# A change to a kernel

A Trainium2 kernel in Tile. Each change is traced through the code before it is run; then its result is given, and at the end why.

## The inputs

From the reference program:

~~~python
D_MODEL = 2048
BATCH = 1
SEQ = 256
DEPTH = 1
EPS = 1e-6
N_BRANCH = 3
BRANCH_WIDTH = D_MODEL // 4
SGU_GROUPS = 8
SGU_GROUP_DIM = BRANCH_WIDTH // SGU_GROUPS
SGU_CHUNK = 128
MOBA_HEADS = 8
MOBA_HEAD_DIM = BRANCH_WIDTH // MOBA_HEADS
MOBA_BLOCK = 256
MOBA_TOPK = 3
MOBA_QBLOCK = 64
POOL_WINDOWS = (2, 4, 8, 16)
POOL_GROUPS = 4
POOL_GROUP_DIM = BRANCH_WIDTH // POOL_GROUPS
IN_SPLIT_POINTS = tuple(BRANCH_WIDTH * i for i in range(1, 7))
IN_WIDTH = 6 * BRANCH_WIDTH + N_BRANCH * D_MODEL
D_FF = 11 * D_MODEL // 4
CONV_WIDTH = 3
N_MOD = 6
kernel_name = "hybrid_sgu_moba_pool_block"
_first_inputs = setup_inputs
_narrow_inputs = setup_inputs
~~~

The reference program's inputs, by name, type and shape:

~~~text
x: float32 [1, 256, 2048]
c: float32 [1, 2048]
g_pre_mix: float32 [1, 2048]
g_post_mix: float32 [1, 2048]
g_pre_ffn: float32 [1, 2048]
g_post_ffn: float32 [1, 2048]
w_ada: float32 [1, 2048, 12288]
b_ada: float32 [1, 12288]
w_in: float32 [1, 2048, 9216]
b_in: float32 [1, 9216]
sgu_norm_g: float32 [1, 512]
sgu_w: float32 [1, 8, 128, 128]
sgu_b: float32 [1, 8, 128]
pool_w: float32 [1, 4, 128, 128]
pool_scale: float32 [1, 512]
w_sgu_out: float32 [1, 512, 2048]
w_moba_out: float32 [1, 512, 2048]
w_pool_out: float32 [1, 512, 2048]
w_out: float32 [1, 2048, 2048]
w_up: float32 [1, 2048, 11264]
w_conv: float32 [1, 3, 11264]
b_conv: float32 [1, 11264]
w_down: float32 [1, 5632, 2048]
~~~

## The kernel

This version passes the check below.

~~~python
from collections import deque
from contextlib import ExitStack
import concourse.bass as bass
import concourse.tile as tile
from concourse import mybir
from concourse.masks import make_identity
from concourse._compat import with_exitstack
F32 = mybir.dt.float32
F32R = mybir.dt.float32r
AF = mybir.ActivationFunctionType
ALU = mybir.AluOpType
AX = mybir.AxisListType
P = 128
T = 256
D = 2048
KT = D // P
BW = 512
NH = 8
HD = 64
DFF = 11 * D // 4
NJ = DFF // BW
EPS = 1e-6
P4_BUFS = 24
RAW_BUFS = 4
HL_BUFS = 6
LOAD_AHEAD = 4
SPLIT_AHEAD = 2
SPLITS = (2, 2, 4, 4, 4)
GATES_PRE = (0, 1)
@with_exitstack
def kernel_body(
    ctx: ExitStack, tc: tile.TileContext,
    x, c, g_pre_mix, g_post_mix, g_pre_ffn, g_post_ffn, w_ada, b_ada, w_in, b_in,
    sgu_norm_g, sgu_w, sgu_b, pool_w, pool_scale, w_sgu_out, w_moba_out, w_pool_out,
    w_out, w_up, w_conv, b_conv, w_down, out,
):
    nc = tc.nc
    x, out = x[0], out[0]
    w_ada, w_in, w_out, w_up, w_down = w_ada[0], w_in[0], w_out[0], w_up[0], w_down[0]
    w_branch = (w_sgu_out[0], w_moba_out[0], w_pool_out[0])
    cp = ctx.enter_context(tc.tile_pool(name="cp", bufs=1))
    pp4 = ctx.enter_context(tc.tile_pool(name="p4", bufs=P4_BUFS))
    raws = ctx.enter_context(tc.tile_pool(name="raws", bufs=RAW_BUFS))
    hls = ctx.enter_context(tc.tile_pool(name="hls", bufs=HL_BUFS))
    accs = ctx.enter_context(tc.tile_pool(name="accs", bufs=4))
    ps_acc = ctx.enter_context(tc.tile_pool(name="ps_acc", bufs=3, space=bass.MemoryType.PSUM))
    ps_misc = ctx.enter_context(tc.tile_pool(name="ps_misc", bufs=2, space=bass.MemoryType.PSUM))
    def p4(name, shape=(4, 256), dt=F32):
        return pp4.tile([P, *shape], dt, name=name, tag="p4")
    def acc_ps(name):
        return ps_acc.tile([P, 4, 256], F32, name=name, tag="acc")
    def misc_ps(name):
        return ps_misc.tile([P, 512], F32, name=name, tag="misc")
    def row512(name):
        return accs.tile([P, 512], F32, name=name, tag="row")
    def bcast(src, off, n):
        return bass.AP(tensor=src.tensor, offset=src.offset + off, ap=[[0, P], [1, n]])
    def rows(src, off, n):
        return bass.AP(tensor=src.tensor, offset=src.offset + off, ap=[[P, n], [1, P]])
    crow = cp.tile([16, P], F32, name="crow")
    nc.sync.dma_start(crow, rows(c, 0, 16))
    xq = {}
    def load_x(q, eng):
        xq[q] = p4(f"x{q}", (2, 512))
        eng.dma_start(xq[q], x[:, q * 512:(q + 1) * 512].rearrange("(a p) n -> p a n", p=P))
    for q in range(4):
        load_x(q, nc.sync)
    t1 = cp.tile([108, P], F32, name="t1")
    t2 = cp.tile([96, P], F32, name="t2")
    nc.scalar.dma_start(t2, rows(b_ada, 0, 96))
    nc.scalar.dma_start(t1[0:16], rows(g_pre_mix, 0, 16))
    nc.scalar.dma_start(t1[16:32], rows(g_pre_ffn, 0, 16))
    nc.scalar.dma_start(t1[32:104], rows(b_in, 0, 72))
    nc.scalar.dma_start(t1[104:108], rows(pool_scale, 0, 4))
    ident = cp.tile([P, P], F32, name="ident")
    make_identity(nc, ident)
    ones = cp.tile([P, P], F32, name="ones")
    nc.vector.memset(ones, 1.0)
    inv32 = cp.tile([P, 1], F32, name="inv32")
    nc.vector.memset(inv32, 1.0 / 32.0)
    eps = cp.tile([P, 1], F32, name="eps")
    nc.vector.memset(eps, EPS)
    crow_s = cp.tile([16, P], F32, name="crow_s")
    nc.scalar.activation(crow_s, crow, AF.Silu)
    cond = cp.tile([P, 16], F32, name="cond")
    pt = misc_ps("pt_c")
    nc.tensor.transpose(pt[:, :16], crow_s, ident[:16, :16])
    nc.vector.tensor_copy(cond, pt[:, :16])
    condrep = cp.tile([P, 16, 32], F32, name="condrep")
    nc.vector.tensor_copy(condrep, cond[:, :, None].to_broadcast([P, 16, 32]))
    cols = cp.tile([P, 108], F32, name="cols")
    bada = cp.tile([P, 96], F32, name="bada")
    gpm, gpf, bin_c, psc = cols[:, 0:16], cols[:, 16:32], cols[:, 32:104], cols[:, 104:108]
    bq = cp.tile([P, 4], F32, name="bq")
    def load_cols():
        pt = misc_ps("pt_t1")
        nc.tensor.transpose(pt[:, :108], t1, ident[:108, :108])
        nc.vector.tensor_copy(cols, pt[:, :108])
        pt = misc_ps("pt_t2")
        nc.tensor.transpose(pt[:, :96], t2, ident[:96, :96])
        nc.vector.tensor_copy(bada, pt[:, :96])
        nc.vector.tensor_scalar(bq, bin_c[:, 8:12], 0.125, None, op0=ALU.mult)
    dist = cp.tile([P, 384], F32, name="dist")
    nc.gpsimd.iota(dist[:, 0:128], pattern=[[-1, 128]], base=0, channel_multiplier=1,
                   allow_small_or_imprecise_dtypes=True)
    nc.gpsimd.iota(dist[:, 128:384], pattern=[[-1, 256]], base=128, channel_multiplier=1,
                   allow_small_or_imprecise_dtypes=True)
    nc.gpsimd.affine_select(out=dist[:, 0:128], in_=dist[:, 0:128], pattern=[[-1, 128]],
                            compare_op=ALU.is_ge, fill=1.0e30, base=0, channel_multiplier=1)
    nc.gpsimd.affine_select(out=dist[:, 128:384], in_=dist[:, 128:384], pattern=[[-1, 256]],
                            compare_op=ALU.is_ge, fill=1.0e30, base=128, channel_multiplier=1)
    rcnt = cp.tile([P, 4, 16], F32, name="rcnt")
    nc.gpsimd.iota(rcnt, pattern=[[0, 4], [1, 16]], base=1, channel_multiplier=0,
                   allow_small_or_imprecise_dtypes=True)
    for gi in range(4):
        nc.vector.tensor_scalar(rcnt[:, gi], rcnt[:, gi], float(2 ** (gi + 1)), None, op0=ALU.min)
    nc.vector.reciprocal(rcnt, rcnt)
    s1 = cp.tile([P, 16], F32, name="s1")
    sh1 = cp.tile([P, 16], F32, name="sh1")
    s2 = cp.tile([P, 16], F32, name="s2")
    sh2 = cp.tile([P, 16], F32, name="sh2")
    late = {}
    def load_mix_params():
        late["bvb"] = bvb = cp.tile([P, 2, 512], F32, name="bvb")
        nc.gpsimd.dma_start(bvb[:, 0], bcast(b_in, 512, 512))
        nc.gpsimd.dma_start(bvb[:, 1], bcast(b_in, 2048, 512))
        late["sng"] = sng = cp.tile([P, 512], F32, name="sng")
        nc.gpsimd.dma_start(sng, bcast(sgu_norm_g, 0, 512))
        late["poolw"] = poolw = cp.tile([P, 4, 128], F32, name="poolw")
        nc.gpsimd.dma_start(poolw, pool_w[0].rearrange("g c d -> c g d"))
        late["bsb"] = bsb = cp.tile([P, 4, 128], F32, name="bsb")
        for half in range(2):
            nc.gpsimd.dma_start(
                bsb[half * 64:half * 64 + 64],
                bass.AP(tensor=sgu_b.tensor, offset=sgu_b.offset + half * 128,
                        ap=[[0, 64], [256, 4], [1, 128]]))
    cv = cp.tile([P, 4, 88], F32, name="cv")
    def load_conv_params():
        for i in range(4):
            t3 = row512(f"t3_{i}")
            src = rows(w_conv, i * 2 * DFF, 88) if i < 3 else rows(b_conv, 0, 88)
            nc.gpsimd.dma_start(t3[:88, :128], src)
            late["t3", i] = t3
    def conv_param_cols():
        pt = misc_ps("pt_t3")
        for i in range(4):
            nc.tensor.transpose(pt[:, i * 88:i * 88 + 88], late["t3", i][:88, :128], ident[:88, :88])
        nc.vector.tensor_copy(cv, pt[:, :352].rearrange("p (a b) -> p a b", a=4))
    def rstd_from_sums(ss, name, n=D):
        r = cp.tile([P, 2], F32, name=name)
        nc.vector.tensor_reduce(r, ss, axis=AX.X, op=ALU.add)
        nc.scalar.activation(r, r, AF.Sqrt, bias=eps, scale=1.0 / n)
        nc.vector.reciprocal(r, r)
        return r
    def sum_squares(src, ss, q):
        for tt in range(2):
            junk = row512("junk")
            nc.scalar.activation(junk, src[:, tt], AF.Square, accum_out=ss[:, tt, q:q + 1])
    def diag_of(r, name):
        d = cp.tile([P, 2, P], F32, name=name, tag="diag")
        for tt in range(2):
            nc.vector.tensor_scalar(d[:, tt], ident, r[:, tt:tt + 1], None, op0=ALU.mult)
        return d
    def scaled_transpose(xq, d, kk, name):
        pt = misc_ps(name)
        for a in range(2):
            for tt in range(2):
                nc.tensor.matmul(pt[:, a * 256 + tt * 128:a * 256 + tt * 128 + 128],
                                 xq[:, tt, (kk + a) * 128:(kk + a + 1) * 128], d[:, tt],
                                 start=True, stop=True)
        return pt
    def split_act(dst_h, dst_l, src):
        nc.scalar.activation(dst_h, src, AF.Copy)
        nc.vector.tensor_tensor(dst_l, src, dst_h.bitcast(F32), op=ALU.subtract)
    def mm_b(ps, w, act, first, last):
        n = len(w)
        for i, (wh, wl) in enumerate(w):
            xh, xl = act(i)
            for nb in range(4):
                s = slice(nb * 128, nb * 128 + 128)
                st = first and i == 0 and nb % 2 == 0
                sp = last and i == n - 1
                nc.tensor.matmul(ps[:, nb], wh[:, s], xh, start=st, stop=False, skip_group_check=True)
                nc.tensor.matmul(ps[:, nb], wh[:, s], xl, start=False, stop=False, skip_group_check=True)
                nc.tensor.matmul(ps[:, nb], wl[:, s], xh, start=False, stop=sp, skip_group_check=True)
    def mm_a(ps, w, act, first, last):
        n = len(w)
        psv = ps.rearrange("p (a b) t -> p a (b t)", a=2)
        for i, (wh, wl) in enumerate(w):
            xh, xl = act(i)
            for tt in range(2):
                s = slice(tt * 128, tt * 128 + 128)
                st = first and i == 0
                sp = last and i == n - 1
                nc.tensor.matmul(psv[:, tt], xh[:, s], wh, start=st, stop=False)
                nc.tensor.matmul(psv[:, tt], xh[:, s], wl, start=False, stop=False)
                nc.tensor.matmul(psv[:, tt], xl[:, s], wh, start=False, stop=sp)
    items = []
    side = deque()
    pending = []
    def w_item(src, k0, nk, c0, *uses):
        w = 512 * len(uses)
        items.append(dict(kind="w", src=src[k0 * P:(k0 + nk) * P, c0:c0 + w], nk=nk, w=w, use=uses))
    def load(it):
        raw = raws.tile([P, 2048], F32, name="raw", tag="raw")
        v = raw[:, :it["nk"] * it["w"]].rearrange("p (k n) -> p k n", n=it["w"])
        nc.sync.dma_start(v, it["src"].rearrange("(k p) n -> p k n", p=P))
        it["raw"] = v
    def prep(it):
        if it["kind"] == "w":
            it["hl"] = []
            for u in range(it["w"] // 512):
                cs = slice(u * 512, u * 512 + 512)
                hl = []
                for k in range(0, it["nk"], 2):
                    n = min(2, it["nk"] - k)
                    h = hls.tile([P, 2, 512], F32R, name="wh", tag="wh")
                    l = hls.tile([P, 2, 512], F32R, name="wl", tag="wl")
                    nc.scalar.activation(h[:, :n], it["raw"][:, k:k + n, cs], AF.Copy)
                    nc.vector.tensor_tensor(l[:, :n], it["raw"][:, k:k + n, cs], h[:, :n].bitcast(F32),
                                            op=ALU.subtract)
                    hl += [(h[:, a], l[:, a]) for a in range(n)]
                it["hl"].append(hl)
        elif it["kind"] == "adad":
            it["use"](it["raw"])
    def fin_col(src, scale, sec, kt0, n):
        ps = misc_ps("fin")
        for i in range(n):
            nc.tensor.matmul(ps[:, i:i + 1], src[:, i * 128:i * 128 + 128], scale,
                             start=True, stop=True)
        b = bada[:, sec * 16 + kt0:sec * 16 + kt0 + n]
        if sec in (1, 4):
            dst, g = (s1, gpm) if sec == 1 else (s2, gpf)
            d = dst[:, kt0:kt0 + n]
            nc.vector.tensor_tensor(d, ps[:, :n], b, op=ALU.add)
            nc.vector.scalar_tensor_tensor(d, d, 1.0, g[:, kt0:kt0 + n], op0=ALU.add, op1=ALU.mult)
        else:
            d = (sh1 if sec == 0 else sh2)[:, kt0:kt0 + n]
            nc.vector.tensor_tensor(d, ps[:, :n], b, op=ALU.add)
    def ada_pe(sec, kt0, n):
        w = n * P
        kc = 16
        while kc * w > 2048:
            kc //= 2
        st = {}
        res = []
        for k0 in range(0, 16, kc):
            def use(raw, k0=k0):
                if k0 == 0:
                    st["ps"] = misc_ps("gemv")
                for kk in range(kc):
                    k = k0 + kk
                    q = k % 4
                    nc.tensor.matmul(st["ps"][q * 32:q * 32 + 32, :w], condrep[:, k], raw[:, kk],
                                     start=k < 4, stop=k >= 12)
                if k0 + kc == 16:
                    r = row512("grow")
                    nc.scalar.activation(r[:, :w], st["ps"][:, :w], AF.Copy)
                    fin_col(r, inv32, sec, kt0, n)
            c0 = sec * D + kt0 * P
            res.append(dict(kind="adap", src=w_ada[k0 * P:(k0 + kc) * P, c0:c0 + w], nk=kc, w=w, use=use))
        return res
    gtg = {}
    def ada_dve(sec, cb):
        st = {}
        res = []
        row = sec in (2, 5)
        for k0 in range(0, 16, 4):
            def use(raw, k0=k0):
                if k0 == 0:
                    st["a"], st["b"] = row512("acca"), row512("accb")
                    if row:
                        nc.vector.memset(st["a"], 0.0)
                        off = sec * D + cb * 512
                        nc.gpsimd.dma_start(st["a"][0:1], bass.AP(
                            tensor=b_ada.tensor, offset=b_ada.offset + off, ap=[[0, 1], [1, 512]]))
                for kk in range(4):
                    k = k0 + kk
                    a = st["b" if k % 2 == 0 else "a"]
                    sc = cond[:, k:k + 1]
                    if k == 0 or (k == 1 and not row):
                        nc.vector.tensor_scalar(a, raw[:, kk], sc, None, op0=ALU.mult)
                    else:
                        nc.vector.scalar_tensor_tensor(a, raw[:, kk], sc, a, op0=ALU.mult, op1=ALU.add)
                if k0 == 12:
                    a = st["a"]
                    nc.vector.tensor_tensor(a, a, st["b"], op=ALU.add)
                    def fin():
                        if row:
                            ps = misc_ps("gtrow")
                            nc.tensor.matmul(ps, ones, a, start=True, stop=True)
                            g = gtg[sec, cb // 2][:, cb % 2]
                            nc.vector.tensor_tensor(g, ps, g, op=ALU.mult)
                        else:
                            fin_col(a, ones[:, 0:1], sec, cb * 4, 4)
                    side.appendleft([fin])
            c0 = sec * D + cb * 512
            res.append(dict(kind="adad", src=w_ada[k0 * P:(k0 + 4) * P, c0:c0 + 512], nk=4, w=512, use=use))
        return res
    def load_gtg(sec):
        src = g_post_mix if sec == 2 else g_post_ffn
        for h in range(2):
            t = p4(f"gtg{sec}_{h}", (2, 512))
            nc.gpsimd.dma_start(t, bcast(src, h * 1024, 1024))
            gtg[sec, h] = t
    ss1 = cp.tile([P, 2, 4], F32, name="ss1")
    xn = {}
    def x_stats():
        for q in range(4):
            sum_squares(xq[q], ss1, q)
        r = rstd_from_sums(ss1, "r1")
        d = diag_of(r, "diag1")
        for q in range(4):
            xn[q] = p4(f"xn{q}")
            for a in range(2):
                pt = scaled_transpose(xq[q], d, a * 2, "ptx")
                nc.vector.tensor_copy(xn[q][:, a * 2:a * 2 + 2].rearrange("p a t -> p (a t)"), pt)
            del xq[q]
    hh, hl = {}, {}
    def make_h(kt0, n):
        q, o = kt0 // 4, kt0 % 4
        if o == 0:
            hh[q], hl[q] = p4(f"hh{q}", dt=F32R), p4(f"hl{q}", dt=F32R)
        v = xn[q][:, o:o + n]
        for i in range(n):
            k = kt0 + i
            nc.vector.tensor_scalar(v[:, i], v[:, i], s1[:, k:k + 1], sh1[:, k:k + 1],
                                    op0=ALU.mult, op1=ALU.add)
        split_act(hh[q][:, o:o + n], hl[q][:, o:o + n], v)
    def h_of(kt0):
        return lambda i: (hh[(kt0 + i) // 4][:, (kt0 + i) % 4], hl[(kt0 + i) // 4][:, (kt0 + i) % 4])
    part = {}
    gate = {}
    def bias4(dst, src, func, col0, scale=1.0, bias=None):
        for nb in range(4):
            b = bin_c[:, col0 + nb:col0 + nb + 1] if bias is None else bias[:, nb:nb + 1]
            nc.scalar.activation(dst[:, nb], src[:, nb], func, bias=b, scale=scale)
    def v2(t):
        return t.rearrange("p (a b) t -> p a (b t)", a=2)
    def fin_block(name):
        p = part[name]
        if name == "u":
            bias4(p, p, AF.Gelu_apprx_tanh, 0)
        elif name == "v":
            nc.vector.tensor_tensor(v2(p), v2(p), late["bvb"][:, 0:1].to_broadcast([P, 2, 512]), op=ALU.add)
            nc.scalar.activation(p, p, AF.Gelu_apprx_tanh)
        elif name == "q":
            bias4(p, p, AF.Identity, 8, scale=0.125, bias=bq)
        elif name == "k":
            bias4(p, p, AF.Identity, 12)
        elif name == "a":
            nc.vector.tensor_tensor(v2(p), v2(p), late["bvb"][:, 1:2].to_broadcast([P, 2, 512]), op=ALU.add)
        elif name == "z":
            bias4(p, p, AF.Identity, 20)
    def gate_name(b, j):
        return f"g{b}{j}"
    def block_cols(name):
        if name[0] == "g":
            return 3072 + int(name[1]) * D + int(name[2]) * 512
        return 512 * "uvqkaz".index(name)
    cur = {}
    def block_use(name, kt0, nk, final, full):
        first = full and kt0 == 0 or not full
        def use(hl_):
            if first:
                cur[name] = acc_ps("ps_" + name)
            ps = cur[name]
            last = final if full else True
            (mm_a if name in "va" else mm_b)(ps, hl_, h_of(kt0), first, last)
            if not last:
                return
            def evac():
                if full:
                    g = gate[name] = p4(name)
                    b, j = int(name[1]), int(name[2])
                    bias4(g, ps, AF.Sigmoid, 24 + b * 16 + j * 4)
                    return
                if kt0 == 0:
                    part[name] = p4("part_" + name)
                    nc.scalar.activation(part[name], ps, AF.Copy)
                else:
                    nc.vector.tensor_tensor(part[name], part[name], ps, op=ALU.add)
                if final and name[0] != "g":
                    fin_block(name)
                elif final:
                    gate[name] = part[name]
            pending.append(evac)
        return use
    def block_items(names, kt0, nk, final, full):
        m = max(1, 4 // nk)
        while names:
            g = [names[0]]
            while len(g) < min(m, len(names)) and block_cols(names[len(g)]) == block_cols(g[0]) + 512 * len(g):
                g.append(names[len(g)])
            w_item(w_in, kt0, nk, block_cols(g[0]), *[block_use(x_, kt0, nk, final, full) for x_ in g])
            names = names[len(g):]
    def presplit_sigmoids(names):
        def f():
            for name in names:
                b, j = int(name[1]), int(name[2])
                bias4(gate[name], gate[name], AF.Sigmoid, 24 + b * 16 + j * 4)
        return f
    yh, yl = {}, {}
    def y_tiles(b):
        yh[b], yl[b] = p4(f"yh{b}", dt=F32R), p4(f"yl{b}", dt=F32R)
    sg = {}
    def sgu_w_load():
        sg["w"] = p4("sguw", (8, 128))
        nc.gpsimd.dma_start(sg["w"], sgu_w[0].rearrange("g t s -> t g s"))
        nc.gpsimd.affine_select(out=sg["w"], in_=sg["w"], pattern=[[0, 8], [-1, 128]],
                                compare_op=ALU.is_ge, fill=0.0, base=0, channel_multiplier=1)
    def sgu_wT():
        sg["wT"] = p4("sguwT", (8, 128))
        for h in range(2):
            pt = misc_ps("pt_w")
            for g in range(4):
                nc.tensor.transpose(pt[:, g * 128:g * 128 + 128], sg["w"][:, h * 4 + g], ident)
            nc.vector.tensor_copy(sg["wT"][:, h * 4:h * 4 + 4].rearrange("p a b -> p (a b)"), pt)
    def sgu_ln():
        gv = v2(part["v"])
        st = cp.tile([P, 2, 6], F32, name="bnst")
        mv = cp.tile([P, 2, 2], F32, name="bnmv")
        for tt in range(2):
            nc.vector.bn_stats(st[:, tt], gv[:, tt])
            nc.vector.bn_aggr(mv[:, tt], st[:, tt])
        rs = cp.tile([P, 2], F32, name="bnrs")
        nc.scalar.activation(rs, mv[:, :, 1], AF.Sqrt, bias=eps)
        nc.vector.reciprocal(rs, rs)
        nm = cp.tile([P, 2], F32, name="bnnm")
        for tt in range(2):
            nc.vector.scalar_tensor_tensor(nm[:, tt:tt + 1], mv[:, tt, 0:1], -1.0, rs[:, tt:tt + 1],
                                           op0=ALU.mult, op1=ALU.mult)
            nc.scalar.activation(gv[:, tt], gv[:, tt], AF.Identity, bias=nm[:, tt:tt + 1],
                                 scale=rs[:, tt:tt + 1])
        nc.vector.tensor_tensor(gv, gv, late["sng"][:, None, :].to_broadcast([P, 2, 512]), op=ALU.mult)
    def sgu_mix():
        vn = v2(part["v"])
        ps = acc_ps("sgu_ps")
        for cch in range(2):
            for g in range(8):
                o = (g % 2) * 64
                nc.tensor.matmul(ps[o:o + 64, g // 2, cch * 128:cch * 128 + 128],
                                 vn[:, cch, g * 64:g * 64 + 64], sg["wT"][:, g],
                                 start=True, stop=True)
        sg["ps"] = ps
    def sgu_fin():
        m = p4("sgu_m")
        for cch in range(2):
            s = slice(cch * 128, cch * 128 + 128)
            nc.vector.tensor_tensor(m[:, :, s], sg["ps"][:, :, s], late["bsb"], op=ALU.add)
        nc.vector.tensor_tensor(m, m, part["u"], op=ALU.mult)
        y_tiles(0)
        split_act(yh[0], yl[0], m)
        del part["u"], part["v"]
    pl = {}
    def pool_sums():
        z = part["z"]
        a, b = p4("pool_a"), p4("pool_b")
        src, bufs = z, (a, b)
        pl["w"] = []
        for lev in range(4):
            k = 1 << lev
            dst = bufs[lev % 2]
            nc.vector.tensor_tensor(dst[:, lev:, k:], src[:, lev:, k:], src[:, lev:, :-k], op=ALU.add)
            nc.scalar.activation(dst[:, lev:, :k], src[:, lev:, :k], AF.Copy)
            pl["w"].append(dst[:, lev])
            src = dst
        pl["p"] = b
    def pool_means():
        z = part["z"]
        hd = cp.tile([P, 4, 16], F32, name="pool_head")
        for gi in range(4):
            w = pl["w"][gi]
            nc.vector.tensor_tensor(hd[:, gi], w[:, :16], rcnt[:, gi], op=ALU.mult)
            nc.vector.scalar_tensor_tensor(w, w, 0.5 ** (gi + 1), z[:, gi], op0=ALU.mult, op1=ALU.subtract)
            nc.vector.tensor_tensor(w[:, :16], hd[:, gi], z[:, gi, :16], op=ALU.subtract)
    def pool_mm():
        ps = pl["ps"] = acc_ps("pool_ps")
        for gi in range(4):
            nc.tensor.matmul(ps[:, gi], late["poolw"][:, gi], pl["w"][gi], start=True, stop=True)
    def pool_fin():
        y = p4("pool_y")
        for gi in range(4):
            nc.vector.tensor_scalar(y[:, gi], pl["ps"][:, gi], psc[:, gi:gi + 1], None, op0=ALU.mult)
        y_tiles(2)
        split_act(yh[2], yl[2], y)
        del part["z"]
        pl.clear()
    at = {}
    def at_alloc():
        at["s1"] = [p4(f"s1_{g}") for g in range(2)]
        at["s0"] = p4("s0", (8, 128))
    def qk_of(h):
        o = (h % 2) * 64
        return part["q"][o:o + 64, h // 2], part["k"][o:o + 64, h // 2]
    def slope(h):
        return -(2.0 ** -(h + 1))
    def at_s1(g):
        ps = [misc_ps(f"at_s1_{par}") for par in range(2)]
        for i in range(2):
            for par in range(2):
                q, k = qk_of(g * 4 + i * 2 + par)
                nc.tensor.matmul(ps[par][:, i * 256:i * 256 + 256], q[:, 128:256], k, start=True, stop=True)
        for par in range(2):
            for i in range(2):
                h = i * 2 + par
                nc.vector.scalar_tensor_tensor(at["s1"][g][:, h], dist[:, 128:384], slope(g * 4 + h),
                                               ps[par][:, i * 256:i * 256 + 256], op0=ALU.mult, op1=ALU.add)
    def at_s0():
        ps = [misc_ps(f"at_s0_{par}") for par in range(2)]
        for i in range(4):
            for par in range(2):
                q, k = qk_of(i * 2 + par)
                nc.tensor.matmul(ps[par][:, i * 128:i * 128 + 128], q[:, 0:128], k[:, 0:128],
                                 start=True, stop=True)
        for par in range(2):
            for i in range(4):
                h = i * 2 + par
                nc.vector.scalar_tensor_tensor(at["s0"][:, h], dist[:, 0:128], slope(h),
                                               ps[par][:, i * 128:i * 128 + 128], op0=ALU.mult, op1=ALU.add)
    at_mx = cp.tile([P, 16], F32, name="at_mx")
    at_sm = cp.tile([P, 16], F32, name="at_sm")
    def at_max():
        for g in range(2):
            nc.vector.tensor_reduce(at_mx[:, g * 4:g * 4 + 4], at["s1"][g], axis=AX.X, op=ALU.max)
        nc.vector.tensor_reduce(at_mx[:, 8:16], at["s0"], axis=AX.X, op=ALU.max)
        nc.vector.tensor_scalar(at_mx, at_mx, -1.0, None, op0=ALU.mult)
    def at_exp(lo, hi):
        for i in range(lo, hi):
            t = at["s1"][i // 4][:, i % 4] if i < 8 else at["s0"][:, i - 8]
            nc.scalar.activation(t, t, AF.Exp, bias=at_mx[:, i:i + 1], accum_out=at_sm[:, i:i + 1])
    def at_norm():
        nc.vector.reciprocal(at_sm, at_sm)
        for i in range(16):
            t = at["s1"][i // 4][:, i % 4] if i < 8 else at["s0"][:, i - 8]
            nc.scalar.activation(t, t, AF.Copy, scale=at_sm[:, i:i + 1])
    def at_pt_alloc():
        at["pt0"] = [p4(f"pt0_{g}") for g in range(2)]
        at["pt1"] = p4("pt1", (8, 128))
    def at_pt0(h0):
        pt = misc_ps("at_pt0")
        for i in range(2):
            h = h0 + i
            nc.tensor.transpose(pt[:, i * 256:i * 256 + 128], at["s0"][:, h], ident)
            nc.tensor.transpose(pt[:, i * 256 + 128:i * 256 + 256], at["s1"][h // 4][:, h % 4, 0:128], ident)
        nc.scalar.activation(at["pt0"][h0 // 4][:, h0 % 4:h0 % 4 + 2].rearrange("p a b -> p (a b)"),
                             pt, AF.Copy)
    def at_pt1(h0):
        pt = misc_ps("at_pt1")
        for i in range(4):
            h = h0 + i
            nc.tensor.transpose(pt[:, i * 128:i * 128 + 128], at["s1"][h // 4][:, h % 4, 128:256], ident)
        nc.scalar.activation(at["pt1"][:, h0:h0 + 4].rearrange("p a b -> p (a b)"), pt, AF.Copy)
    def at_pv(h0):
        va = v2(part["a"])
        if h0 == 0:
            y_tiles(1)
        ps = misc_ps("at_pv")
        for i in range(4):
            h = h0 + i
            o = (h % 2) * 64
            c0 = (i // 2) * 256
            nc.tensor.matmul(ps[o:o + 64, c0:c0 + 256], va[:, 0, h * 64:h * 64 + 64],
                             at["pt0"][h // 4][:, h % 4], start=True, stop=False)
            nc.tensor.matmul(ps[o:o + 64, c0 + 128:c0 + 256], va[:, 1, h * 64:h * 64 + 64],
                             at["pt1"][:, h], start=False, stop=True)
        nb = h0 // 2
        split_act(yh[1][:, nb:nb + 2].rearrange("p a b -> p (a b)"),
                  yl[1][:, nb:nb + 2].rearrange("p a b -> p (a b)"), ps)
    def at_done():
        at.clear()
        del part["q"], part["k"], part["a"]
    mh, ml = {}, {}
    def branch_item(b, j):
        def use(w):
            ps = acc_ps("ps_br")
            mm_b(ps, w, lambda i: (yh[b][:, i], yl[b][:, i]), True, True)
            def evac():
                g = gate[gate_name(b, j)]
                nc.vector.tensor_tensor(g, g, ps, op=ALU.mult)
                if b:
                    g0 = gate[gate_name(0, j)]
                    nc.vector.tensor_tensor(g0, g0, g, op=ALU.add)
                    del gate[gate_name(b, j)]
                if b == 2:
                    mh[j], ml[j] = p4(f"mh{j}", dt=F32R), p4(f"ml{j}", dt=F32R)
                    split_act(mh[j], ml[j], g0)
                    del gate[gate_name(0, j)]
            pending.append(evac)
        w_item(w_branch[b], 0, 4, j * 512, use)
    ss2 = cp.tile([P, 2, 4], F32, name="ss2")
    ss3 = cp.tile([P, 2, 4], F32, name="ss3")
    ss4 = cp.tile([P, 2, 4], F32, name="ss4")
    yg = {}
    x2 = {}
    def out_item(n, kc):
        def use(w):
            if kc == 0:
                cur["o"] = acc_ps("ps_out")
            ps = cur["o"]
            mm_a(ps, w, lambda i: (mh[kc][:, i], ml[kc][:, i]), kc == 0, kc == 3)
            if kc == 3:
                def evac():
                    yg[n] = p4(f"yg{n}", (2, 512))
                    nc.vector.tensor_tensor(yg[n], v2(ps), gtg[2, n // 2][:, n % 2:n % 2 + 1]
                                            .to_broadcast([P, 2, 512]), op=ALU.mult)
                    sum_squares(v2(ps), ss2, n)
                pending.append(evac)
        w_item(w_out, kc * 4, 4, n * 512, use)
    def residual():
        r = rstd_from_sums(ss2, "r2")
        for n in range(4):
            x2[n] = xq[n]
        for tt in range(2):
            for n in range(4):
                nc.vector.scalar_tensor_tensor(x2[n][:, tt], yg[n][:, tt], r[:, tt:tt + 1], x2[n][:, tt],
                                               op0=ALU.mult, op1=ALU.add)
                junk = row512("junk2")
                nc.scalar.activation(junk, x2[n][:, tt], AF.Square, accum_out=ss3[:, tt, n:n + 1])
        r = rstd_from_sums(ss3, "r3")
        late["d2"] = diag_of(r, "diag2")
        yg.clear()
    def make_h2(q):
        hh[q], hl[q] = p4(f"h2h{q}", dt=F32R), p4(f"h2l{q}", dt=F32R)
        hf = p4(f"h2f{q}")
        for a in range(2):
            pt = scaled_transpose(x2[q], late["d2"], a * 2, "ptx2")
            for i in range(2):
                o = a * 2 + i
                k = q * 4 + o
                src = pt[:, i * 256:i * 256 + 256]
                nc.scalar.activation(hf[:, o], src, AF.Identity, scale=s2[:, k:k + 1], bias=sh2[:, k:k + 1])
                nc.scalar.activation(hh[q][:, o], src, AF.Identity, scale=s2[:, k:k + 1], bias=sh2[:, k:k + 1])
                nc.vector.tensor_tensor(hl[q][:, o], hf[:, o], hh[q][:, o].bitcast(F32), op=ALU.subtract)
    zc = {}
    ah, al = {}, {}
    y2 = {}
    def up_item(j, half, kc):
        c0 = half * DFF + j * 512
        key = (j, half)
        def use(w):
            if kc == 0:
                cur[key] = acc_ps("ps_up")
            if j == 0 and half == 0:
                make_h2(kc)
            ps = cur[key]
            mm_b(ps, w, h_of(kc * 4), kc == 0, kc == 3)
            if kc == 3:
                del cur[key]
                def conv(nb):
                    def f():
                        if nb == 0:
                            zc[key] = p4(f"zc{half}")
                        z = zc[key]
                        m = half * (NJ * 4) + j * 4 + nb
                        nc.scalar.activation(z[:, nb], ps[:, nb], AF.Identity, scale=cv[:, 2, m:m + 1],
                                             bias=cv[:, 3, m:m + 1])
                        nc.vector.scalar_tensor_tensor(z[:, nb, 1:], ps[:, nb, :-1], cv[:, 1, m:m + 1],
                                                       z[:, nb, 1:], op0=ALU.mult, op1=ALU.add)
                        nc.vector.scalar_tensor_tensor(z[:, nb, 2:], ps[:, nb, :-2], cv[:, 0, m:m + 1],
                                                       z[:, nb, 2:], op0=ALU.mult, op1=ALU.add)
                        if nb == 3 and half == 0:
                            nc.scalar.activation(z, z, AF.Gelu_apprx_tanh)
                        if nb == 3 and half == 1:
                            g = zc.pop((j, 0))
                            nc.vector.tensor_tensor(z, g, z, op=ALU.mult)
                            ah[j], al[j] = p4("ah", dt=F32R), p4("al", dt=F32R)
                            split_act(ah[j], al[j], z)
                            del zc[key]
                    return f
                side.append([conv(0), conv(1)])
                side.append([conv(2), conv(3)])
        w_item(w_up, kc * 4, 4, c0, use)
    def down_item(j, n):
        def use(w):
            ps = acc_ps("ps_dn")
            mm_a(ps, w, lambda i: (ah[j][:, i], al[j][:, i]), True, True)
            def evac():
                if j == 0:
                    y2[n] = p4(f"y2_{n}", (2, 512))
                    nc.scalar.activation(y2[n], v2(ps), AF.Copy)
                else:
                    nc.vector.tensor_tensor(y2[n], y2[n], v2(ps), op=ALU.add)
                if j == NJ - 1:
                    sum_squares(y2[n], ss4, n)
                    nc.vector.tensor_tensor(y2[n], y2[n], gtg[5, n // 2][:, n % 2:n % 2 + 1]
                                            .to_broadcast([P, 2, 512]), op=ALU.mult)
                if n == 3:
                    del ah[j], al[j]
            pending.append(evac)
        w_item(w_down, j * 4, 4, n * 512, use)
    def finish():
        r = rstd_from_sums(ss4, "r4")
        for n in range(4):
            for tt in range(2):
                nc.vector.scalar_tensor_tensor(x2[n][:, tt], y2[n][:, tt], r[:, tt:tt + 1], x2[n][:, tt],
                                               op0=ALU.mult, op1=ALU.add)
                (nc.sync if tt else nc.scalar).dma_start(
                    out[tt * P:(tt + 1) * P, n * 512:(n + 1) * 512], x2[n][:, tt])
    def call(fn):
        items.append(dict(kind="call", use=fn))
    def mix(a, b):
        global_n = len(a)
        res, bi = [], 0
        for i, it in enumerate(a):
            res.append(it)
            want = (i + 1) * len(b) // global_n
            res += b[bi:want]
            bi = want
        return res + b[bi:]
    def take_items(fn):
        n = len(items)
        fn()
        res = items[n:]
        del items[n:]
        return res
    pre = list("uvqkaz") + [gate_name(b, j) for b in range(3) for j in GATES_PRE]
    starts = [sum(SPLITS[:i]) for i in range(len(SPLITS))]
    call(load_cols)
    call(x_stats)
    items += ada_pe(1, 0, SPLITS[0]) + ada_pe(0, 0, SPLITS[0])
    call(lambda: make_h(0, SPLITS[0]))
    for i, n in enumerate(SPLITS):
        final = i == len(SPLITS) - 1
        def blocks(names):
            block_items(names, starts[i], n, final, False)
        if not final:
            k2, n2 = starts[i + 1], SPLITS[i + 1]
            items += mix(take_items(lambda: blocks(pre)), ada_pe(1, k2, n2) + ada_pe(0, k2, n2))
            call(lambda k2=k2, n2=n2: make_h(k2, n2))
            if i == 0:
                call(load_mix_params)
                call(sgu_w_load)
        else:
            blocks(pre[:6])
            call(lambda: side.extend([
                [sgu_wT], [sgu_ln, pool_sums], [sgu_mix, at_alloc], [sgu_fin, lambda: at_s1(0)],
                [lambda: at_s1(1)], [at_s0], [pool_means], [at_max, lambda: at_exp(0, 16), pool_mm],
                [pool_fin, at_norm], [at_pt_alloc, lambda: at_pt0(0), lambda: at_pt0(2)],
                [lambda: at_pt0(4), lambda: at_pt0(6)], [lambda: at_pt1(0), lambda: at_pt1(4)],
                [lambda: at_pv(0)], [lambda: at_pv(4)], [at_done],
                [presplit_sigmoids([gate_name(b, j) for j in GATES_PRE for b in range(3)])],
            ]))
            blocks(pre[6:])
    rest = [j for j in range(4) if j not in GATES_PRE]
    def gate_full(j):
        for b in range(3):
            for kc in range(4):
                block_items([gate_name(b, j)], kc * 4, 4, kc == 3, True)
    def phase_mix():
        for j in rest[:-1]:
            gate_full(j)
        for j in list(GATES_PRE) + rest[:-1]:
            for b in range(3):
                branch_item(b, j)
        gate_full(rest[-1])
        for b in range(3):
            branch_item(b, rest[-1])
    ada2 = []
    for sec in (4, 3, 2):
        for cb in range(4):
            ada2 += ada_dve(sec, cb)
    main = take_items(phase_mix)
    wo = take_items(lambda: [out_item(n, kc) for n in range(4) for kc in range(4)])
    main = main + wo
    merged = mix(main[:-3], ada2)
    call(lambda: side.append([lambda: load_gtg(2)]))
    pos = next(i for i, it in enumerate(merged) if it is wo[0])
    merged.insert(pos, dict(kind="call", use=lambda: (load_conv_params(), [load_x(q, nc.gpsimd) for q in range(4)])))
    merged.insert(pos + 4, dict(kind="call", use=conv_param_cols))
    items += merged + main[-3:]
    call("flush")
    call(residual)
    def up_block(j):
        for half in range(2):
            for kc in range(4):
                up_item(j, half, kc)
    def down_block(j):
        for n in range(4):
            down_item(j, n)
    def ffn():
        up_block(0)
        for j in range(1, NJ):
            up_block(j)
            down_block(j - 1)
        down_block(NJ - 1)
    ff = take_items(ffn)
    ada3 = []
    for cb in range(4):
        ada3 += ada_dve(5, cb)
    ff.insert(8, dict(kind="call", use=lambda: load_gtg(5)))
    items += ff[:12] + mix(ff[12:80], ada3) + ff[80:]
    call("flush")
    call(finish)
    stream = [it for it in items if it["kind"] != "call"]
    state = {"l": 0, "p": 0, "u": 0}
    def flush():
        for f in pending:
            f()
        pending.clear()
    for it in items:
        if it["kind"] == "call":
            if it["use"] == "flush":
                flush()
                while side:
                    for f in side.popleft():
                        f()
            else:
                it["use"]()
            continue
        u = state["u"]
        while state["l"] < min(len(stream), u + LOAD_AHEAD + 1):
            load(stream[state["l"]])
            state["l"] += 1
        while state["p"] < min(len(stream), u + SPLIT_AHEAD + 1):
            prep(stream[state["p"]])
            state["p"] += 1
        flush()
        if it["kind"] == "w":
            for f, hl_ in zip(it["use"], it["hl"]):
                f(hl_)
        elif it["kind"] == "adap":
            it["use"](it["raw"])
        it.pop("hl", None)
        it.pop("raw", None)
        state["u"] += 1
        if it["kind"] == "w" and side:
            for f in side.popleft():
                f()
_INS = ['x', 'c', 'g_pre_mix', 'g_post_mix', 'g_pre_ffn', 'g_post_ffn', 'w_ada', 'b_ada', 'w_in', 'b_in',
        'sgu_norm_g', 'sgu_w', 'sgu_b', 'pool_w', 'pool_scale', 'w_sgu_out', 'w_moba_out', 'w_pool_out',
        'w_out', 'w_up', 'w_conv', 'b_conv', 'w_down']
_OUTS = [((1, 256, 2048), 'float32')]
def kernel(**inputs):
    import numpy as _np
    import concourse.bacc as _bacc
    import concourse.tile as _tile
    from concourse import mybir as _mybir
    from concourse.bass_utils import run_bass_kernel_spmd as _run
    nc = _bacc.Bacc("TRN2", target_bir_lowering=False, num_devices=1)
    arrays, args = {}, []
    for name in _INS:
        a = _np.ascontiguousarray(inputs[name])
        arrays[f"in_{name}_dram"] = a
        args.append(nc.dram_tensor(f"in_{name}_dram", a.shape, _mybir.dt.from_np(a.dtype), kind="ExternalInput").ap())
    for i, (shape, dtype) in enumerate(_OUTS):
        dt = _mybir.dt.from_np(_np.dtype(dtype))
        args.append(nc.dram_tensor(f"out_{i}_dram", shape, dt, kind="ExternalOutput").ap())
    with _tile.TileContext(nc) as tc:
        kernel_body(tc, *args)
    r = _run(nc, [arrays], core_ids=[0])
    got = tuple(r.results[0][f"out_{i}_dram"] for i in range(len(_OUTS)))
    return got[0]
~~~

## The check

Each version is built for the chip and then run in the instruction-level simulator with its race detector on. The run must end, and the outputs must be finite and agree with the reference within bounds. A version can fail by a data race, a semaphore race, a deadlock, NaN or inf, wrong values, a read of memory that it has not written, or a refusal by the build. The simulator fills memory that was never written with NaN and refuses most reads of bytes that still belong to an earlier tile. Tile gives a tile its slot at its first write; tiles of one tag take their slots in the order in which the code first writes them, while other ready work may be reordered; a deadlock over slots is found when the kernel is built.

## Change 1, to the kernel above

~~~diff
--- before.py
+++ after.py
@@ -20,13 +20,16 @@
 DFF = 11 * D // 4
 NJ = DFF // BW
 EPS = 1e-6
-P4_BUFS = 24
+P4_BUFS = 22
 RAW_BUFS = 4
 HL_BUFS = 6
 LOAD_AHEAD = 4
 SPLIT_AHEAD = 2
 SPLITS = (2, 2, 4, 4, 4)
 GATES_PRE = (0, 1)
+ADA2 = tuple((sec, cb) for sec in (4, 3, 2) for cb in range(4))
+ADA2_PE = ()
+ADA2_CUTS = (0, 0)
 @with_exitstack
 def kernel_body(
     ctx: ExitStack, tc: tile.TileContext,
@@ -53,6 +56,8 @@
         return ps_misc.tile([P, 512], F32, name=name, tag="misc")
     def row512(name):
         return accs.tile([P, 512], F32, name=name, tag="row")
+    def ldma(dst, src):
+        tc.keep_in_program_order(nc.sync.dma_start(dst, src))
     def bcast(src, off, n):
         return bass.AP(tensor=src.tensor, offset=src.offset + off, ap=[[0, P], [1, n]])
     def rows(src, off, n):
@@ -60,11 +65,11 @@
     crow = cp.tile([16, P], F32, name="crow")
     nc.sync.dma_start(crow, rows(c, 0, 16))
     xq = {}
-    def load_x(q, eng):
+    def load_x(q, late_):
         xq[q] = p4(f"x{q}", (2, 512))
-        eng.dma_start(xq[q], x[:, q * 512:(q + 1) * 512].rearrange("(a p) n -> p a n", p=P))
+        (ldma if late_ else nc.sync.dma_start)(xq[q], x[:, q * 512:(q + 1) * 512].rearrange("(a p) n -> p a n", p=P))
     for q in range(4):
-        load_x(q, nc.sync)
+        load_x(q, False)
     t1 = cp.tile([108, P], F32, name="t1")
     t2 = cp.tile([96, P], F32, name="t2")
     nc.scalar.dma_start(t2, rows(b_ada, 0, 96))
@@ -122,15 +127,15 @@
     late = {}
     def load_mix_params():
         late["bvb"] = bvb = cp.tile([P, 2, 512], F32, name="bvb")
-        nc.gpsimd.dma_start(bvb[:, 0], bcast(b_in, 512, 512))
-        nc.gpsimd.dma_start(bvb[:, 1], bcast(b_in, 2048, 512))
+        ldma(bvb[:, 0], bcast(b_in, 512, 512))
+        ldma(bvb[:, 1], bcast(b_in, 2048, 512))
         late["sng"] = sng = cp.tile([P, 512], F32, name="sng")
-        nc.gpsimd.dma_start(sng, bcast(sgu_norm_g, 0, 512))
+        ldma(sng, bcast(sgu_norm_g, 0, 512))
         late["poolw"] = poolw = cp.tile([P, 4, 128], F32, name="poolw")
-        nc.gpsimd.dma_start(poolw, pool_w[0].rearrange("g c d -> c g d"))
+        ldma(poolw, pool_w[0].rearrange("g c d -> c g d"))
         late["bsb"] = bsb = cp.tile([P, 4, 128], F32, name="bsb")
         for half in range(2):
-            nc.gpsimd.dma_start(
+            ldma(
                 bsb[half * 64:half * 64 + 64],
                 bass.AP(tensor=sgu_b.tensor, offset=sgu_b.offset + half * 128,
                         ap=[[0, 64], [256, 4], [1, 128]]))
@@ -139,7 +144,7 @@
         for i in range(4):
             t3 = row512(f"t3_{i}")
             src = rows(w_conv, i * 2 * DFF, 88) if i < 3 else rows(b_conv, 0, 88)
-            nc.gpsimd.dma_start(t3[:88, :128], src)
+            ldma(t3[:88, :128], src)
             late["t3", i] = t3
     def conv_param_cols():
         pt = misc_ps("pt_t3")
@@ -272,7 +277,7 @@
                     if row:
                         nc.vector.memset(st["a"], 0.0)
                         off = sec * D + cb * 512
-                        nc.gpsimd.dma_start(st["a"][0:1], bass.AP(
+                        ldma(st["a"][0:1], bass.AP(
                             tensor=b_ada.tensor, offset=b_ada.offset + off, ap=[[0, 1], [1, 512]]))
                 for kk in range(4):
                     k = k0 + kk
@@ -300,8 +305,8 @@
     def load_gtg(sec):
         src = g_post_mix if sec == 2 else g_post_ffn
         for h in range(2):
-            t = p4(f"gtg{sec}_{h}", (2, 512))
-            nc.gpsimd.dma_start(t, bcast(src, h * 1024, 1024))
+            t = cp.tile([P, 2, 512], F32, name=f"gtg{sec}_{h}", tag=f"gtg{h}")
+            ldma(t, bcast(src, h * 1024, 1024))
             gtg[sec, h] = t
     ss1 = cp.tile([P, 2, 4], F32, name="ss1")
     xn = {}
@@ -406,7 +411,7 @@
     sg = {}
     def sgu_w_load():
         sg["w"] = p4("sguw", (8, 128))
-        nc.gpsimd.dma_start(sg["w"], sgu_w[0].rearrange("g t s -> t g s"))
+        ldma(sg["w"], sgu_w[0].rearrange("g t s -> t g s"))
         nc.gpsimd.affine_select(out=sg["w"], in_=sg["w"], pattern=[[0, 8], [-1, 128]],
                                 compare_op=ALU.is_ge, fill=0.0, base=0, channel_multiplier=1)
     def sgu_wT():
@@ -716,6 +721,9 @@
         return res
     pre = list("uvqkaz") + [gate_name(b, j) for b in range(3) for j in GATES_PRE]
     starts = [sum(SPLITS[:i]) for i in range(len(SPLITS))]
+    ada2 = []
+    for i, (sec, cb) in enumerate(ADA2):
+        ada2 += ada_pe(sec, cb * 4, 4) if i in ADA2_PE else ada_dve(sec, cb)
     call(load_cols)
     call(x_stats)
     items += ada_pe(1, 0, SPLITS[0]) + ada_pe(0, 0, SPLITS[0])
@@ -726,12 +734,19 @@
             block_items(names, starts[i], n, final, False)
         if not final:
             k2, n2 = starts[i + 1], SPLITS[i + 1]
-            items += mix(take_items(lambda: blocks(pre)), ada_pe(1, k2, n2) + ada_pe(0, k2, n2))
+            extra = []
+            if i == len(SPLITS) - 2:
+                extra = ada2[:ADA2_CUTS[0]]
+                del ada2[:ADA2_CUTS[0]]
+            items += mix(take_items(lambda: blocks(pre)), ada_pe(1, k2, n2) + ada_pe(0, k2, n2) + extra)
             call(lambda k2=k2, n2=n2: make_h(k2, n2))
+            if i == 1:
+                call(lambda: load_gtg(2))
             if i == 0:
                 call(load_mix_params)
                 call(sgu_w_load)
         else:
+            pos = len(items)
             blocks(pre[:6])
             call(lambda: side.extend([
                 [sgu_wT], [sgu_ln, pool_sums], [sgu_mix, at_alloc], [sgu_fin, lambda: at_s1(0)],
@@ -742,6 +757,9 @@
                 [presplit_sigmoids([gate_name(b, j) for j in GATES_PRE for b in range(3)])],
             ]))
             blocks(pre[6:])
+            n1 = ADA2_CUTS[1]
+            items[pos:] = mix(items[pos:], ada2[:n1])
+            del ada2[:n1]
     rest = [j for j in range(4) if j not in GATES_PRE]
     def gate_full(j):
         for b in range(3):
@@ -756,17 +774,12 @@
         gate_full(rest[-1])
         for b in range(3):
             branch_item(b, rest[-1])
-    ada2 = []
-    for sec in (4, 3, 2):
-        for cb in range(4):
-            ada2 += ada_dve(sec, cb)
     main = take_items(phase_mix)
     wo = take_items(lambda: [out_item(n, kc) for n in range(4) for kc in range(4)])
     main = main + wo
     merged = mix(main[:-3], ada2)
-    call(lambda: side.append([lambda: load_gtg(2)]))
     pos = next(i for i, it in enumerate(merged) if it is wo[0])
-    merged.insert(pos, dict(kind="call", use=lambda: (load_conv_params(), [load_x(q, nc.gpsimd) for q in range(4)])))
+    merged.insert(pos, dict(kind="call", use=lambda: (load_conv_params(), [load_x(q, True) for q in range(4)])))
     merged.insert(pos + 4, dict(kind="call", use=conv_param_cols))
     items += merged + main[-3:]
     call("flush")
~~~

### Trace

1. Diff in order.
- `P4_BUFS` goes from 24 to 22. New constants `ADA2`, `ADA2_PE = ()`, `ADA2_CUTS = (0, 0)`.
- `ldma` issues on `nc.sync` through `tc.keep_in_program_order`.
- `load_x` takes a flag. The mix parameters, `t3`, the `b_ada` row and `sguw` move from the gpsimd queue to sync.
- `gtg` leaves tag `p4` for pool `cp`, tags `gtg0` and `gtg1`, one slot each.
- `ada2` is built earlier, with empty cuts.
- `load_gtg(2)` becomes a call after split 1.
- The side entry for `load_gtg(2)` goes away.

2. Space. A p4 slot is 4*256*4 = 4096 B. Two fewer slots free 8192 B, and `gtg0` plus `gtg1` add 2*(2*512*4) = 8192 B. The sum is unchanged.

3. Is each moved DMA legal? All are plain fp32 copies with no cast and no accumulate. The Trainium skill's DMA page says plain copies may be issued from SP. The `b_ada` row follows its `memset` of the same tile, and Tile orders that overlap. The closing line is `nc.vector.memset(st["a"], 0.0)`, traced before `ldma`.

4. `gtg` names and lifetimes. `load_gtg(2)` writes `gtg[2, h]` before any `fin` of section 2. `load_gtg(5)` reuses the tags. It waits for the last reader of `gtg[2, h]`, the `evac` of `out_item`, which is earlier in code and needs nothing from section 5. That closes.

5. Schedule lists. With `ADA2_CUTS = (0, 0)`, `extra` is empty and `mix(items[pos:], [])` returns the same list. `ada2` keeps 48 items. These hunks alter nothing else.

6. Do 22 p4 slots suffice up to the last split? After split 0: 12 `part` tiles (`u v q k a z` and six gates), `hh0`, `hl0`, `sguw`, and `xn0..3` make 19. `make_h(4)` has 12+1+4+3 = 20. `make_h(8)` has 12+1+6+2 = 21. `make_h(12)` has 12+1+8+1 = 22. This fits exactly, and `xn3` then leaves.

7. First side groups. `sgu_wT` needs 8+12+`sguw`+`sguwT` = 22, and `sguw` leaves after its transposes. `pool_sums` takes `pool_a` (22); `pool_b` must wait. Can it be served? `sgu_mix` needs only `sguwT`, `part["v"]` and an `acc` bank pair, so it may go ahead and it frees `sguwT` and `v`. Live with `pool_b`: 8+11+2 = 21. `sgu_m` makes 22, `u` leaves, and `yh0` makes 22 again. `yl0` waits for `z`, which `pool_means` releases in place, without a p4 allocation. So this part can move on.

8. Does PSUM permit that advance? `pool_ps` follows `ps_g20`, `ps_g21` and `ps_g02` on tag `acc`. The first two evacuate into existing `part` tiles. Even if `ps_g02` stays held, `acc` has three slots and `sgu_ps` is released by the add into `sgu_m`. `pool_mm` therefore runs and frees `pool_a` and `pool_b`.

9. Attention scores. Live now: `hh`/`hl` 8, gates 6, `q k a` 3, `yh0 yl0` 2 = 19. `s1_0`, `s1_1` and `s0` bring it to 22. The matmuls of `at_s0` are the last readers of `q` and `k`, so it falls to 20.

10. `pool_fin`. It first writes `pool_y` (21), then `y_tiles(2)` and `split_act(yh[2], yl[2], y)`: `yh2` (22), `yl2` (23). `pool_y` is still live, because the subtraction that writes `yl2` reads it. Can anything else leave first?
- `hh`/`hl` are read by `gate_full(2)` and by `gate_full(rest[-1])`, far later, behind gate tiles that also need slots.
- The six gates are read by `presplit_sigmoids` and then by the branch evacuations, which themselves need `yh`/`yl` of all branches; `g00` and `g01` stay through b = 2.
- `yh0`/`yl0` are read by `branch_item(0, j)` up to j = 3, after `gate_full(3)`.
- `part["a"]` is read by `at_pv`, which needs `pt0`, `pt1`.
- `s1_0`, `s1_1`, `s0` are read by transposes whose results land in `pt0_*` and `pt1`, p4 tiles first written after `yl2`.

No release is reachable, so `yl2` waits for ever.

11. Does a looser slot order save it? Suppose `yl2` were placed and `pool_y` freed. The resident set is 8+6+1 (`a`)+4 (`yh0 yl0 yh2 yl2`)+3 (`s1_0 s1_1 s0`) = 22. `at_pt0(0)` needs `pt0_0` (23), and `at_pt0(4)` needs `pt0_1` (24) before `s0` can leave, since `s0` holds heads 0 to 7. So the attention stage wants 24 on its own, with no `gtg` tile among them. With 24 slots it fits this far; with 22 it is short by two.

12. Cross-check against the passing constant of 24. There `gtg2` enters by the last side group, after `at_done` has released `pt0_*`, `pt1` and `a`, so the two `gtg` tiles never overlapped this peak. Taking them out of p4 therefore lowers nothing here. In strict code order, `g02` (evacuated after its kc = 3 item) would land between `pt0_0` and `pt0_1` and raise the count to 25. That tight spot is not settled by the printed lines, and the finding does not rest on it: 24 is the need without `g02`.

13. Could attention run wholly before `pool_y`? It would need `pt0_0` to take a slot ahead of `pool_y`, against the code order of first writes. `pool_ps` is also complete early, since step 7 forced the pool chain forward, so `pool_y` and `yh2` are ready as soon as `q` and `k` leave.

14. Remaining places. The late `load_x`, `t3` and `sguw` loads have written sources and readers under the same names. What `keep_in_program_order` does beyond its name is not printed, and nothing rests on it.

15. Weighing. Space, names, DMA legality and `gtg` reuse all close. The cut from 24 to 22 slots does not: `yl2` becomes the 23rd live p4 tile while every holder waits on work behind it, and `pt0_1` would be the 24th. The forecast is a slot deadlock, found when the kernel is built.

Verdict before the run: it deadlocks (chance of passing: 10 in 100).

### Result

The version deadlocked.

~~~text
DeadlockException: Deadlock detected!
Tile yl2_3680 (needed by I-3682, InstTensorTensor from kernel.py::179) is waiting for a slot of tag 'p4' of pool 'p4' (bufs=22); all of that tag's slots are held by hh0_303, hh1_1156, hh2_1907, hh3_2654, hl0_304, hl1_1157, hl2_1908, hl3_2655, part_a_486, part_g00_567, part_g01_569, part_g10_623, part_g11_625, part_g20_698, part_g21_700, pool_y_3674, s0_3229, s1_0_3227, s1_1_3228, yh0_3294, yh2_3679, yl0_3295.
Tile fin_3850 (needed by I-3851, InstMatmult from kernel.py::234) is waiting for a slot of tag 'misc' of pool 'ps_misc' (bufs=2); all of that tag's slots are held by at_pt0_3767, at_pt0_3773.
Tile ps_br_4417 (needed by I-4418, InstMatmult from kernel.py::188) is waiting for a slot of tag 'acc' of pool 'ps_acc' (bufs=3); all of that tag's slots are held by ps_g02_3465, ps_g12_3801, ps_g22_4110.
Tile acca_4475 (needed by I-4478, InstTensorScalarPtr from kernel.py::287) is waiting for a slot of tag 'row' of pool 'accs' (bufs=4); all of that tag's slots are held by acca_3458, acca_3859, acca_4168, accb_4476.
Tile wh_4551 (needed by I-4553, InstActivation from kernel.py::224) is waiting for a slot of tag 'wh' (without tag= or offset=, a tile's tag is its name) of pool 'hls' (bufs=6); all of that tag's slots are held by wh_4315, wh_4319, wh_4409, wh_4413, wh_4484, wh_4488.
Tile raw_4549 (needed by I-4550, InstDMACopy from kernel.py::212) is waiting for a slot of tag 'raw' (without tag= or offset=, a tile's tag is its name) of pool 'raws' (bufs=4); all of that tag's slots are held by raw_4395, raw_4473, raw_4482, raw_4541.
If the tiles on a line above must be live at the same time, raise bufs= for their tag or give some of them another tag.
  line 862, in kernel: with _tile.TileContext(nc) as tc:
~~~

## Trying a fix

Steps 10 and 11 found it: `yl2_3680` waits while `pool_y_3674` and 21 others hold all 22 `p4` slots, and `pt0_1` needs 24. By step 12, code order with `g02` needs 25. The repair gives 26, taking the bytes from `wh` and `wl`, with one item less prepared ahead.

~~~diff
--- before.py
+++ after.py
@@ -21,9 +21,9 @@
 NJ = DFF // BW
 EPS = 1e-6
-P4_BUFS = 22
+P4_BUFS = 26
 RAW_BUFS = 4
-HL_BUFS = 6
+HL_BUFS = 4
 LOAD_AHEAD = 4
-SPLIT_AHEAD = 2
+SPLIT_AHEAD = 1
 SPLITS = (2, 2, 4, 4, 4)
 GATES_PRE = (0, 1)
~~~

Four more `p4` slots cost 16384 B; two fewer slots each for `wh` and `wl` return 16384 B. An item takes at most two of each, so four serve two items. Even in code order `p4` peaks at 26, with `yh1`, `yl1` and `g12`. The risk is a fault behind the first, in the `ldma` order around `t3` and the late `x` loads, where raw loads may queue behind a blocked slot. That risk looks moderate. Chance of passing: 76 in 100.

The patched version passed the check.

The run passed, so the patch cures the fault for the check; the patched version was not run on a chip. It does not show that 26 slots are needed. "`pt0_1` needs 24" is false: `s0` can leave first, so 23 do without `g02`. "`g02` needs 25" counts strict code order; 24 suffice. "Even in code order `p4` peaks at 26, with `yh1`, `yl1` and `g12`" is false too: the last reads of `pt0_0` are the matmuls of `at_pv(0)`, before `yh1` is written. With `g12` the live tiles are `hh`/`hl` 8, gates 8, `part["a"]`, `pt0_1`, `pt1` and six `yh`/`yl`, which makes 25. The patch gives up one item of prepared overlap. No run tested its three lines apart. The `ldma` order caused no stop.

## Why change 1 failed

The rule that decides the case is that a tile can be written for the first time only when a slot of its tag is free, and a slot that a tile holds becomes free only when the last use of that tile has run. Its first half comes from the check's text and the message.

Before the change, `P4_BUFS = 24` left `yl2` room. Moving `gtg` to `cp` gave nothing back at this point, since `load_gtg(2)` formerly ran as the last side group.

On a chip. The build stops while the instructions are being ordered, so no program exists and nothing reaches a chip.

The trace in hindsight. The forecast was right. Step 10 decided it, and steps 6, 7 and 9 recount correctly at 22, 22 and 22. Step 11 is false where it says that `pt0_1` needs a slot before `s0` can leave. The transposes of `at_pt0(4)` and `at_pt0(6)` write two `misc` tiles, and that tag has two slots, so the last reads of `s0` can end before the first write of `pt0_1`.

The need without `g02` is therefore 23, not 24, and 22 slots are short by one there. The "24th" of step 15 and the closing "24 is the need without `g02`" of step 12 fall with it. Step 12's 25 holds only if each instruction runs in strict code order. With `g02` between `pt0_0` and `pt0_1` the need is 24, which agrees with the first kernel, which passed with 24 slots. The verdict did not rest on these counts, because the stop at `yl2` comes earlier.

Step 13's "complete early" is a guess about scheduling; the printed holders agree with its outcome, as `q` and `k` are gone and `pool_y` and `yh2` are placed. The patched version has 26 slots, which is enough on either count, so its pass does not tell the counts apart.

To carry over. When a pool's `bufs` is cut because some tiles moved out of it, count the live tiles of that tag at its tightest stage and check that the moved tiles were live there. An unchanged byte total does not show that the slots suffice.
